# A change to a kernel

A Trainium2 kernel in Tile. Each change is traced through the code before it is run; then its result is given, and at the end why.

## The inputs

From the reference program:

~~~python
D_MODEL = 1024
BATCH = 1
SEQ = 1024
DEPTH = 1
DEC_BATCH = 1
DEC_SEQ = 1024
PAST_LEN = 128
HEAD_DIM = 64
A_HEADS = 8
A_KV = 2
B_HEADS = 8
B_KV = 2
A_WIDTH = A_HEADS * HEAD_DIM
B_WIDTH = B_HEADS * HEAD_DIM
WINDOW = 128
BLOCK = 128
N_META = 16
GRID_W = 64
ROPE_THETA = 10000.0
LN_EPS = 1e-5
RMS_EPS = 1e-6
NEG_INF = -1e30
ALPHA = (2.0 * DEPTH) ** 0.25
BETA = (8.0 * DEPTH) ** -0.25
IN_SPLITS = (A_HEADS * HEAD_DIM, A_KV * HEAD_DIM, A_KV * HEAD_DIM, A_WIDTH,
             B_HEADS * HEAD_DIM, B_KV * HEAD_DIM, B_KV * HEAD_DIM, B_WIDTH,
             D_MODEL, D_MODEL)
D_IN = sum(IN_SPLITS)
kernel_name = "hybrid_window_axial_gqa_encoder"
_drawn_inputs = setup_inputs
def setup_inputs(seed: int = 0) -> dict:
    key = jax.random.key(seed)
    ks = jax.random.split(key, 13)
    f32 = jnp.float32
    return {
        "x_prompt": jax.random.normal(ks[0], (BATCH, SEQ, D_MODEL), f32),
        "x_sample": jax.random.normal(ks[1], (DEC_BATCH, DEC_SEQ, D_MODEL), f32),
        "meta_tokens": jax.random.normal(ks[2], (N_META, D_MODEL), f32),
        "w_in": jax.random.normal(ks[3], (DEPTH, D_MODEL, D_IN), f32) * D_MODEL ** -0.5,
        "attn_a_sink": jax.random.normal(ks[4], (DEPTH, A_HEADS), f32) * 0.5,
        "q_norm_b": 1.0 + 0.02 * jax.random.normal(ks[5], (DEPTH, HEAD_DIM), f32),
        "k_norm_b": 1.0 + 0.02 * jax.random.normal(ks[6], (DEPTH, HEAD_DIM), f32),
        "w_branch_a": jax.random.normal(ks[7], (DEPTH, A_WIDTH, D_MODEL), f32) * (A_WIDTH ** -0.5 * BETA),
        "w_branch_b": jax.random.normal(ks[8], (DEPTH, B_WIDTH, D_MODEL), f32) * (B_WIDTH ** -0.5 * BETA),
        "w_out": jax.random.normal(ks[9], (DEPTH, D_MODEL, D_MODEL), f32) * (D_MODEL ** -0.5 * BETA),
        "ln_gain": 1.0 + 0.02 * jax.random.normal(ks[10], (DEPTH, D_MODEL), f32),
        "ln_bias": 0.02 * jax.random.normal(ks[11], (DEPTH, D_MODEL), f32),
    }
def setup_inputs(seed=0):
    import zlib
    import numpy as np
    out = dict(_drawn_inputs(seed))
    spreads = {}
    factors = {'meta_tokens': 8.0,
     'w_in': 4.794,
     'attn_a_sink': 8.0,
     'q_norm_b': 8.0,
     'k_norm_b': 8.0,
     'w_branch_a': 5.43,
     'w_branch_b': 8.0,
     'w_out': 4.8,
     'ln_gain': 2.919,
     'ln_bias': 2.83}
    for name, (base, spread) in spreads.items():
        noise = np.random.default_rng([zlib.crc32(name.encode()), seed]).standard_normal(out[name].shape)
        drawn = base * np.exp(spread * noise) if base else spread * noise
        out[name] = __import__('jax').numpy.asarray(drawn.astype(out[name].dtype))
    for name, factor in factors.items():
        out[name] = (out[name] * factor).astype(out[name].dtype)
    return out
~~~

## The kernel

This version passes the check below.

~~~python
from contextlib import ExitStack
import heapq
import math
import re
from types import SimpleNamespace
import numpy as np
import concourse.bass as bass
from concourse import mybir
from concourse._compat import with_exitstack
F32 = mybir.dt.float32
F32R = mybir.dt.float32r
BF16 = mybir.dt.bfloat16
I32 = mybir.dt.int32
AF = mybir.ActivationFunctionType
ALU = mybir.AluOpType
AX = mybir.AxisListType
PSUM = bass.MemoryType.PSUM
DRAM = bass.MemoryType.DRAM
P = 128
D = 1024
S = 1024
NT = S // P
KT = D // P
HD = 64
NH = 8
NKV = 2
G = 4
NM = 16
XF = 3
WF1 = 8
GSPLIT = 1
DELAY = {
    "pe": {"pe": 0.0, "act": 0.2, "dve": 0.2, "pool": 0.22, "dma": 0.2},
    "act": {"pe": 0.28, "act": 0.13, "dve": 0.15, "pool": 0.18, "dma": 0.18},
    "dve": {"pe": 0.26, "act": 0.13, "dve": 0.13, "pool": 0.16, "dma": 0.15},
    "pool": {"pe": 0.15, "act": 0.08, "dve": 0.09, "pool": 0.1, "dma": 0.15},
}
TABLES = {AF.Exp: "exp", AF.Tanh: "exp", AF.Sigmoid: "sigmoid"}
TABLE_LOAD = 1.28
DMA_ISSUE, DMA_START, DMA_DONE = 0.475, 1.1, 0.9
PB = (7, 3, 3)
KB = 5
BC, BR = 348, 116
NB = 3
OFF = (3, 3)
ROPE_TAGS = (("rq1", 1), ("rq2", 1), ("rqo", 2))
WSUB = (0, 1, 1, 1)
BOOST = {"rotate": 12, "silu": 12}
LN = (11.2, 18.0)
AT = ({"queries": 15.0, "scores": 8.0, "head": 1.0, "exps": 2.0, "part": 2.5},
      {"queries": 21.0, "scores": 6.0, "head": 4.0, "exps": 1.5, "part": 2.5})
ALPHA = 2.0 ** 0.25
SCALE = HD ** -0.5
NEG = -1e30
COL = {"qa": 0, "ka": 512, "za": 768, "qb": 1280, "kb": 1792, "zb": 2048, "ga": 2560, "gb": 3584}
def constants():
    def table(pos, dim):
        inv = (np.float32(10000.0) ** (-np.arange(0, dim, 2, dtype=np.float32) / np.float32(dim))).astype(np.float32)
        ang = pos.astype(np.float32)[:, None] * inv[None]
        return np.cos(ang), np.sin(ang)
    def ta(pos):
        c, s = table(pos, 64)
        return np.stack([np.concatenate([c, c], 1), np.concatenate([-s, s], 1)], 1)
    def tb(row, col):
        cr, sr = table(row, 32)
        cc, sc = table(col, 32)
        return np.stack([np.concatenate([cr, cr, cc, cc], 1), np.concatenate([-sr, sr, -sc, sc], 1)], 1)
    tok = np.arange(S)
    meta = np.arange(NM)
    tiles = lambda t: np.ascontiguousarray(t.reshape(NT, P, 2, HD).transpose(1, 0, 2, 3)).astype(np.float32)
    c = {}
    c["rope_a"] = tiles(ta(tok + NM))
    c["rope_b"] = tiles(tb(tok // 64, tok % 64))
    c["rope_ma"] = ta(meta).astype(np.float32)
    c["rope_mb"] = tb(meta - NM, meta - NM).astype(np.float32)
    m = np.zeros((P, 400), np.float32)
    q = np.arange(P)[:, None]
    k = np.arange(P)[None, :]
    m[:, 0:128] = np.where(k >= q, 0.0, -NEG)
    m[:, 272:400] = np.where(k <= q, 0.0, -NEG)
    c["mask"] = m
    c["ident"] = np.eye(P, dtype=np.float32)
    return c
class View:
    def __init__(self, buf, shape, dims, box, steps=()):
        self.buf, self.shape, self.dims, self.box, self.steps = buf, tuple(shape), dims, box, steps
    def _with(self, shape, dims, box, *step):
        return View(self.buf, shape, dims, box, self.steps + (step,))
    def __getitem__(self, idx):
        full = idx if isinstance(idx, tuple) else (idx,)
        full += (slice(None),) * (len(self.shape) - len(full))
        shape, dims, box = [], [], list(self.box)
        for i, n, r in zip(full, self.shape, self.dims):
            one = not isinstance(i, slice)
            l, h, _ = (i, i + 1, 1) if one else i.indices(n)
            if r is not None:
                box[r] = (box[r][0] + l, box[r][0] + h)
            if not one:
                shape.append(h - l)
                dims.append(r)
        return self._with(shape, dims, box, "__getitem__", (idx,), {})
    def rearrange(self, pattern, **sizes):
        left, right = (re.findall(r"\([^)]*\)|\S+", side) for side in pattern.split("->"))
        size, dim = dict(sizes), {}
        for group, n, r in zip(left, self.shape, self.dims):
            names = group.strip("()").split()
            known = [size[k] for k in names if k in size]
            for k in names:
                size.setdefault(k, n // math.prod(known))
                dim[k] = r if len(names) == 1 else None
        groups = [g.strip("()").split() for g in right]
        return self._with([math.prod(size[k] for k in g) for g in groups],
                          [dim[g[0]] if len(g) == 1 else None for g in groups], self.box, "rearrange", (pattern,), sizes)
    def bitcast(self, dtype):
        return self._with(self.shape, self.dims, self.box, "bitcast", (dtype,), {})
    def unsqueeze(self, i):
        put = lambda t, v: (*t[:i], v, *t[i:])
        return self._with(put(self.shape, 1), put(self.dims, None), self.box, "unsqueeze", (i,), {})
    def to_broadcast(self, shape):
        return self._with(shape, [None] * len(shape), self.box, "to_broadcast", (shape,), {})
    def real(self):
        ap = self.buf.real
        for name, a, k in self.steps:
            ap = getattr(ap, name)(*a, **k)
        return ap
class Buf:
    def __init__(self, make, space):
        self.make, self.space, self.real, self.uses, self.before, self.ring = make, space, None, [], (), None
        self.over, self.tag = False, None
class Op:
    def __init__(self, eng, name, a, k, cost, views):
        self.eng, self.name, self.a, self.k, self.cost, self.views = eng, name, a, k, cost, views
        self.deps, self.end, self.left, self.next, self.ready = {}, None, 0, [], 0.0
class Engine:
    def __init__(self, plan, real, name):
        self.plan, self.real, self.id = plan, real, name
    def __getattr__(self, name):
        return lambda *a, **k: self.plan.record(self, name, a, k)
class Plan:
    def __init__(self, nc):
        self.ops, self.rings, self.key = [], {}, 0.0
        self.engines = [Engine(self, e, n) for e, n in
                        ((nc.tensor, "pe"), (nc.scalar, "act"), (nc.vector, "dve"), (nc.gpsimd, "pool"), (nc.sync, "dma"))]
        self.free = {e.id: 0.0 for e in self.engines}
        self.bus, self.tables = 0.0, None
    def tile(self, pool, shape, dtype, tag=None, name=None, bufs=1, space="sbuf"):
        name = name or tag
        buf = Buf(lambda: pool.tile(shape, dtype, name=name, **({"tag": tag, "bufs": bufs} if tag else {})), space)
        if tag is None:
            buf.real = buf.make()
        else:
            ring = buf.ring = self.rings.setdefault((id(pool), tag), [])
            buf.tag = tag
            ring.append(buf)
            for o in ring[-1 - bufs:-bufs]:
                o.over = True
            buf.before = [u[0] for o in ring[-1 - bufs:-bufs] + ring[-2 - bufs:-1 - bufs] for u in o.uses]
        return View(buf, shape, range(len(shape)), [(0, n) for n in shape])
    def record(self, eng, name, a, k):
        outs = [k[n] for n in ("out", "accum_out") if n in k]
        if "out" not in k:
            outs.insert(0, a[0])
        views = [v for v in (*a, *k.values()) if isinstance(v, View)]
        op = Op(eng, name, a, k, self.price(eng.id, name, outs[0], views, k), views)
        op.key, op.tables = self.key, TABLES.get(k.get("func", a[2] if name == "activation" and len(a) > 2 else None))
        for v in views:
            assert not v.buf.over, "the slot of a tile is given away before its last use"
            w = any(v is o for o in outs)
            bank = v.buf.space == "psum"
            if w:
                op.deps.update(dict.fromkeys(v.buf.before))
            for d, box, dw in v.buf.uses:
                if d is not op and (bank and d.eng is not eng or (w or dw) and all(
                        l < y and x < h for (l, h), (x, y) in zip(v.box, box))):
                    op.deps[d] = None
        for v in views:
            v.buf.uses.append((op, v.box, any(v is o for o in outs)))
        self.ops.append(op)
    @staticmethod
    def price(eng, name, out, views, k):
        n = max(math.prod(v.shape[1:]) for v in views)
        o = math.prod(out.shape[1:])
        psum = any(v.buf.space == "psum" for v in views)
        if eng == "pe":
            return max(0.109, (o + 32) / 2400 + 0.0045)
        if eng == "act":
            extra = 0.095 * ("bias" in k) + 0.09 * ("accum_out" in k) + 0.12 * (out.shape[0] == 64 and len(out.shape) > 2)
            return (0.055 if psum else 0.095) + o / 1200 + extra
        if eng == "pool":
            return 0.06 + n / 960 if name == "affine_select" else 0.1 + n * 0.00217
        if eng == "dma":
            return math.prod(out.shape) * 4 / 360e3
        fast = not psum and (name == "tensor_copy" or name == "tensor_scalar" and n > 64)
        return 0.068 + n / (1920 if fast else 960)
    @staticmethod
    def delay(d, op):
        if d.eng.id == "dma":
            return DMA_DONE
        return DELAY[d.eng.id][op.eng.id]
    def issue(self):
        done = []
        wait = {e: [] for e in self.free}
        ready = {e: [] for e in self.free}
        for i, op in enumerate(self.ops):
            op.num = (op.key, i)
            for d in op.deps:
                if d.end is None:
                    d.next.append(op)
                    op.left += 1
                else:
                    op.ready = max(op.ready, d.end + self.delay(d, op))
            if not op.left:
                heapq.heappush(wait[op.eng.id], (op.ready, op.num))
        for _ in self.ops:
            t, e = min((self.free[e] if ready[e] else max(self.free[e], wait[e][0][0]), e)
                       for e in self.free if ready[e] or wait[e])
            while wait[e] and wait[e][0][0] <= t:
                heapq.heappush(ready[e], heapq.heappop(wait[e])[1])
            op = self.ops[heapq.heappop(ready[e])[1]]
            if op.tables not in (None, self.tables):
                self.tables = op.tables
                t += TABLE_LOAD
            self.free[e] = op.end = t + op.cost
            if e == "dma":
                self.free[e] = t + DMA_ISSUE
                op.end = self.bus = max(self.bus, t + DMA_START) + op.cost
            for n in op.next:
                n.ready = max(n.ready, op.end + self.delay(op, n))
                n.left -= 1
                if not n.left:
                    heapq.heappush(wait[n.eng.id], (n.ready, n.num))
            done.append(op)
        for op in done:
            for v in op.views:
                b = v.buf
                if b.real is None:
                    for o in b.ring[:b.ring.index(b) + 1]:
                        if o.real is None:
                            o.real = o.make()
            real = lambda v: v.real() if isinstance(v, View) else v
            getattr(op.eng.real, op.name)(*map(real, op.a), **{k: real(v) for k, v in op.k.items()})
        self.ops = []
@with_exitstack
def encoder(ctx, tc, d, out):
    plan = Plan(tc.nc)
    nc = SimpleNamespace(**dict(zip(("tensor", "scalar", "vector", "gpsimd", "sync"), plan.engines)))
    ctx.enter_context(tc.manual_schedule())
    dma = nc.sync.dma_start
    act = nc.scalar.activation
    tt = nc.vector.tensor_tensor
    ptt = nc.gpsimd.tensor_tensor
    mm = nc.tensor.matmul
    def pool(name, bufs, stack=ctx, space="sbuf", **k):
        if space != "sbuf":
            k["space"] = PSUM if space == "psum" else DRAM
        p = stack.enter_context(tc.tile_pool(name=name, bufs=bufs, **k))
        return SimpleNamespace(tile=lambda shape, dtype, tag=None, name=None, bufs=bufs: plan.tile(
            p, shape, dtype, tag, name, bufs, space))
    const = pool("const", 1)
    dram = pool("scratch", 1, space="dram")
    wp = pool("w", 1)
    xp = pool("x", 2)
    ps_b = pool("psb", 1, space="psum")
    def load(pool_, name, shape, src, **k):
        t = pool_.tile(shape, F32, name=name, **k)
        dma(t, src)
        return t
    ysc = [[dram.tile([P, 4, P], F32, name=f"ysc{b}_{i}") for i in range(2 * NT)] for b in range(2)]
    gsc = [[dram.tile([P, 512], F32, name=f"gsc{i}_{c}") for c in range(4)] for i in range(2 * NT)]
    xsc = [[dram.tile([P, KT, P], F32, name=f"xsc{i}_{e}") for e in range(2)] for i in range(2 * NT)]
    def misc():
        return bank("st", 2)
    def bank(tag, bufs, n=512):
        return ps_b.tile([P, n], F32, tag=tag, bufs=bufs)
    def rsqrt_steps(pool, x, n, rows, tag):
        y = pool.tile([P, n], F32, tag=tag + "y", name=tag + "y")[:rows]
        a = pool.tile([P, n], F32, tag=tag + "a", name=tag + "a")[:rows]
        ts, stt = nc.vector.tensor_scalar, nc.vector.scalar_tensor_tensor
        steps = [
            lambda: ts(out=y.bitcast(I32), in0=x.bitcast(I32), scalar1=1, scalar2=None, op0=ALU.logical_shift_right),
            lambda: ts(out=y.bitcast(I32), in0=y.bitcast(I32), scalar1=-1, scalar2=0x5F3759DF, op0=ALU.mult, op1=ALU.add),
        ]
        if n == 1:
            h = pool.tile([P, 1], F32, tag=tag + "h")[:rows]
            return y, steps + [lambda: ts(out=h, in0=x, scalar1=-0.5, scalar2=None, op0=ALU.mult)] + 3 * [
                lambda: stt(out=a, in0=y, scalar=h, in1=y, op0=ALU.mult, op1=ALU.mult),
                lambda: stt(out=y, in0=a, scalar=1.5, in1=y, op0=ALU.add, op1=ALU.mult),
            ]
        steps += 3 * [
            lambda: tt(out=a, in0=y, in1=y, op=ALU.mult),
            lambda: stt(out=a, in0=a, scalar=-0.5, in1=x, op0=ALU.mult, op1=ALU.mult),
            lambda: stt(out=y, in0=a, scalar=1.5, in1=y, op0=ALU.add, op1=ALU.mult),
        ]
        return y, steps
    def rsqrt(*args):
        y, steps = rsqrt_steps(*args)
        for step in steps:
            step()
        return y
    def weight(pool, src, kt, tag, sub=None):
        cols = src.shape[1]
        hi = pool.tile([P, kt, cols], F32R, tag=tag + "h")
        lo = pool.tile([P, kt, cols], F32R, tag=tag + "l")
        n = min(cols, 512)
        def piece(k, o):
            f = stage()
            dma(f, src[k * P:(k + 1) * P, o:o + n])
            act(hi[:, k, o:o + n], f, AF.Copy)
            (sub or tt)(out=lo[:, k, o:o + n], in0=f, in1=hi[:, k, o:o + n].bitcast(F32), op=ALU.subtract)
        return (hi, lo), [lambda k=k, o=o: piece(k, o) for o in range(0, cols, n) for k in range(kt)]
    def load_weight(*args, **k):
        w, pieces = weight(*args, **k)
        for piece in pieces:
            piece()
        return w
    def x_tile():
        return [xp.tile([P, KT, P], F32R, tag="x" + e) for e in "hl"]
    def load_x(src, x=None, k0=0, sub=None):
        hi, lo = x = x or x_tile()
        for k in range(0, src.shape[1], 4):
            f = xp.tile([P, 4, P], F32, tag="xf", bufs=XF)
            dma(f, src[:, k:k + 4])
            r = slice(k0 + k, k0 + k + 4)
            act(hi[:, r], f, AF.Copy)
            (sub or tt)(out=lo[:, r], in0=f, in1=hi[:, r].bitcast(F32), op=ALU.subtract)
        return x
    def keep_x(x, i):
        for t, o in zip(x, xsc[i]):
            dma(o, t.bitcast(F32))
    def kept_x(i):
        x = x_tile()
        for t, o in zip(x, xsc[i]):
            dma(t.bitcast(F32), o)
        return x
    def project(ps, x, w, kt, c0, n, start=True, stop=True):
        xh, xl = x
        wh, wl = w
        for k in range(kt):
            mm(ps, lhsT=xh[:, k], rhs=wh[:, k, c0:c0 + n], start=start and k == 0, stop=False)
            mm(ps, lhsT=xh[:, k], rhs=wl[:, k, c0:c0 + n], start=False, stop=False)
            mm(ps, lhsT=xl[:, k], rhs=wh[:, k, c0:c0 + n], start=False, stop=stop and k == kt - 1)
    def rope(pool, b, src, tab, nh, rows, tags):
        t1, t2, o = (pool.tile([P, nh, HD], F32, tag=tag, name="rope_" + tag, bufs=n)[:rows] for tag, n in tags)
        C, Sn = tab
        tt(out=t1, in0=src, in1=C.unsqueeze(1).to_broadcast([rows, nh, HD]), op=ALU.mult)
        nb, w = (1, 32) if b == 0 else (2, 16)
        s4 = src.rearrange("p h (b s w) -> p h b s w", b=nb, s=2)
        o4 = t2.rearrange("p h (b s w) -> p h b s w", b=nb, s=2)
        n4 = Sn.rearrange("p (b s w) -> p b s w", b=nb, s=2)
        for s in range(2):
            nb4 = n4[:, :, s].unsqueeze(1).to_broadcast([rows, nh, nb, w])
            tt(out=o4[:, :, :, s], in0=s4[:, :, :, 1 - s], in1=nb4, op=ALU.mult)
        if b:
            ptt(out=t1, in0=t1, in1=t2, op=ALU.add)
        def finish(rstd=None):
            if rstd is None:
                ptt(out=o, in0=t1, in1=t2, op=ALU.add)
            else:
                tt(out=o, in0=t1, in1=rstd.unsqueeze(2).to_broadcast([rows, nh, HD]), op=ALU.mult)
            return o
        return finish
    def rms_steps(pool, src, nh, rows, tag):
        sq = pool.tile([P, nh, HD], F32, tag=tag + "s", name=tag + "sq", bufs=1)[:rows]
        act(sq, src, AF.Square)
        ms = pool.tile([P, nh], F32, tag=tag + "ms", name=tag + "ms")[:rows]
        rstd, steps = rsqrt_steps(pool, ms, nh, rows, tag)
        steps = [lambda: nc.vector.reduce_sum(out=ms, in_=sq, axis=AX.X),
                 lambda: nc.vector.tensor_scalar(out=ms, in0=ms, scalar1=1.0 / HD, scalar2=1e-6, op0=ALU.mult, op1=ALU.add)] + steps
        return rstd, steps
    def w_in(c):
        return d["w_in"][:, c:c + 512]
    def gates(x, i, c, w, bank_, pool_, tag=("sg", 2), later=None):
        pg = bank(*bank_)
        project(pg, x, w, KT, 0, 512)
        sg = pool_.tile([P, 512], F32, tag=tag[0], name="sg", bufs=tag[1])
        def store(src=sg):
            act(sg, src, AF.Sigmoid)
            dma(gsc[i][c], sg)
        if later is None:
            store(pg)
        else:
            act(sg, pg, AF.Copy)
            later.append(store)
    GATE = [COL[n] + h for h in (0, 512) for n in ("ga", "gb")]
    ac_ctx, first = ExitStack(), ExitStack()
    ac = pool("ac", 1, ac_ctx)
    ws = pool("ws", 1, first)
    wk = pool("wk1", 2, first)
    stage = lambda: wk.tile([P, 512], F32, tag="wf", bufs=WF1)
    wkv, kv_pieces = weight(ws, d["wkv"], KT, "w2")
    x = x_tile()
    for k in (0, 4):
        load_x(d["xt"][0][:, k:k + 4], x, k)
        for piece in kv_pieces[k:k + 4]:
            piece()
    x1 = load_x(d["xt"][1])
    ident = load(const, "ident", [P, P], d["ident"])
    def rope_tile(b):
        return ac.tile([P, NT, 2, HD], F32, tag=f"rope{b}", bufs=1)
    def fold(o, src, g):
        rows, nt = src.shape[0], src.shape[1]
        ptt(out=o[:, :, 0], in0=src[:, :, 0], in1=g[:rows].unsqueeze(1).to_broadcast([rows, nt, HD]), op=ALU.mult)
        g4 = g[:rows].rearrange("p (b s w) -> p b s w", b=2, s=2)
        for t in range(nt):
            s4 = src[:, t, 1].rearrange("p (b s w) -> p b s w", b=2, s=2)
            o4 = o[:, t, 1].rearrange("p (b s w) -> p b s w", b=2, s=2)
            for s in range(2):
                ptt(out=o4[:, :, s], in0=s4[:, :, s], in1=g4[:, :, 1 - s], op=ALU.mult)
        return o
    gains = ac.tile([P, 2, HD], F32, name="gains")
    for i, n in enumerate(("qg", "kg")):
        dma(gains[:, i], d[n].to_broadcast([P, HD]))
    rope_a = rope_tile(0)
    dma(rope_a, d["rope_a"])
    rope_bk = rope_tile(1)
    dma(rope_bk, d["rope_b"])
    fold(rope_bk, rope_bk, gains[:, 1])
    scratch = lambda name, shape: [[dram.tile(shape, F32, name=f"{name}{b}{g}") for g in range(2)] for b in range(2)]
    kd = scratch("kd", [P, NKV, S])
    vd = scratch("vd", [S, NKV, P])
    vmd = dram.tile([NM, 2, NKV, P], F32, name="vmd")
    def keys_values(ps, rows, tabs, s1, vs):
        kps = [ps[:, b * 256:b * 256 + 128].rearrange("p (v e) -> p v e", v=NKV) for b in range(2)]
        vps = ps.rearrange("p (b c) -> p b c", b=2)[:, :, 128:256].rearrange("p b (v e) -> p b v e", v=NKV)
        rstd, steps = rms_steps(wk, kps[1], NKV, rows, "rq")
        rotated = [rope(wk, b, kps[b], tabs[b], NKV, rows, (ROPE_TAGS, (("ra1", 1), ("ra2", 1), ("rao", 2)))[b]) for b in range(2)]
        act(vs[:, :, :, 0:64], vps, AF.Copy)
        tt(out=vs[:, :, :, 64:128], in0=vps, in1=vs[:, :, :, 0:64].bitcast(F32), op=ALU.subtract)
        for step in steps:
            step()
        kd = [rotated[0](), rotated[1](rstd)]
        tr = bank("sx", 3)[:, 0:2 * P].rearrange("p (b t) -> p b t", b=2)[:, :, :rows]
        for b in range(2):
            nc.tensor.transpose(tr[:, b], kd[b].rearrange("p v e -> p (v e)"), ident[:rows, :rows])
        up, dn = slice(0, 64), slice(64, 128)
        act(s1[up, :, 0], tr[up], AF.Copy)
        act(s1[up, :, 1], tr[dn], AF.Copy)
        act(s1[dn, :, 1], tr[dn], AF.Copy)
        tt(out=s1[dn, :, 0], in0=tr[up], in1=s1[up, :, 0].bitcast(F32), op=ALU.subtract)
        tt(out=s1[dn, :, 1], in0=tr[dn], in1=s1[dn, :, 1].bitcast(F32), op=ALU.subtract)
    def meta():
        xm = xp.tile([P, KT, NM], F32, tag="xf", name="xm", bufs=XF)
        dma(xm, d["metat"])
        rope_m = [load(ac, "rope_ma", [NM, 1, 2, HD], d["rope_ma"].unsqueeze(1)),
                  load(ac, "rope_mb", [NM, 1, 2, HD], d["rope_mb"].unsqueeze(1))]
        fold(rope_m[1], rope_m[1], gains[:, 1])
        xm_ = [wk.tile([P, KT, NM], F32R, tag="xm" + e, bufs=1) for e in "hl"]
        nc.vector.tensor_copy(xm_[0], xm)
        tt(out=xm_[1], in0=xm, in1=xm_[0].bitcast(F32), op=ALU.subtract)
        psm = misc()[:NM]
        project(psm, xm_, wkv, KT, 0, 512)
        s1 = wk.tile([P, 2, NKV, P], F32R, tag="s1")[:, :, :, :NM]
        sv = wk.tile([P, 2, NKV, P], F32R, tag="sv")[:NM]
        keys_values(psm, NM, [(r[:, 0, 0], r[:, 0, 1]) for r in rope_m], s1, sv)
        nc.vector.tensor_copy(mk, s1[:, :, :, 0:NM].bitcast(F32))
        dma(vmd, sv.bitcast(F32))
    mk = ac.tile([P, 2, NKV, NM], F32R, name="mk")
    mask = ac.tile([P, 400], BF16, name="mask")
    nsink = ac.tile([P, NH], F32, name="nsink")
    def attention_constants():
        m = wk.tile([P, 512], F32, tag="sg", name="maskf")[:, 0:400]
        dma(m, d["mask"])
        nc.vector.tensor_copy(mask, m)
        dma(nsink, d["sink"].to_broadcast([P, NH]))
        nc.vector.tensor_scalar_mul(nsink, nsink, -1.0)
    wg = []
    w, late = {}, []
    wg[:] = [load_weight(p_, w_in(c), KT, tag) for p_, tag, c in ((ws, "w3", GATE[0]), (wp, "w1", GATE[1]))]
    for i in range(2 * NT):
        g, t = i // NT, i % NT
        nx = x
        ps = misc()
        keep_x(x, i)
        project(ps, x, wkv, KT, 0, 512)
        if i + 1 < 2 * NT:
            nx = load_x(d["xt"][i + 1]) if i else x1
        s1 = wk.tile([P, 2, NKV, P], F32R, tag="s1")
        sv = wk.tile([P, 2, NKV, P], F32R, tag="sv")
        keys_values(ps, P, [(r[:, t, 0], r[:, t, 1]) for r in (rope_a, rope_bk)], s1, sv)
        ts = slice(t * P, (t + 1) * P)
        for b in range(2):
            dma(kd[b][g][:, :, ts], s1[:, b].bitcast(F32))
            dma(vd[b][g][ts], sv[:, b].bitcast(F32))
        gates(x, i, 1, wg[1], ("o", 1), wk)
        if i == 2 * NT - 1:
            w[0, 1] = load_weight(wp, w_in(COL["za"]), KT, "w1")
        if i >= 2 * NT - 2:
            late.append(x)
        else:
            gates(x, i, 0, wg[0], ("pj", 1), wk)
        if i == 2:
            meta()
            attention_constants()
        if i == 4:
            w[0, 0] = load_weight(wp, w_in(COL["qa"]), KT, "w0")
        x = nx
    gates(late[0], 2 * NT - 2, 0, wg[0], ("pj", 1), wk)
    early = kept_x(0)
    gates(late[1], 2 * NT - 1, 0, wg[0], ("o", 1), wk)
    plan.issue()
    first.close()
    att = ExitStack()
    kvp = pool("kv", 3, att, reuse_waits="tile")
    wk = pool("wk", 2, att, reuse_waits="tile")
    stage = lambda: xp.tile([P, 4, P], F32, tag="xf", name="wf", bufs=XF).rearrange("p a b -> p (a b)")
    line = []
    def at(time, fn, boost=None):
        line.append((time, len(line), fn, BOOST.get(boost, 0.0)))
    chunks = {}
    def window(t):
        return max(t - 1, 0), min(t + 2, NT)
    def keys(b, c):
        if b:
            n = min(S - c * BC, BC)
            return [(False, c * BC, n)] + [(True, 0, NM)] * (c == NB - 1)
        lo, hi = window(c)
        return [(False, lo * P, (c + 1 - lo) * P), (True, 0, NM)] + [(False, (c + 1) * P, P)] * (hi > c + 1)
    def rows(b, c):
        return sum(n for *_, n in keys(b, c)) // (4 if b == 0 else 3) if b == 0 or c < NB - 1 else BR
    def chunk(b, g, e, c):
        if (b, g, e, c) not in chunks:
            at_ = 0
            if e:
                t = kvp.tile([P, 4, NKV, P], F32R, tag="v", name="v", bufs=4)
                r = rows(b, c)
                for meta_, i, m in keys(b, c):
                    while m:
                        j, o = divmod(at_, r)
                        k, w = (m // r * r, m // r) if o == 0 and m >= r else (min(m, r - o), 1)
                        src = vmd[0:NM, b] if meta_ else vd[b][g]
                        dst = t[o:o + k // w, j:j + w].bitcast(F32)
                        dma(dst, src[i:i + k].rearrange("(w p) v e -> p w v e", w=w))
                        at_, i, m = at_ + k, i + k, m - k
            else:
                t = kvp.tile([P, NKV, 400], F32R, tag="k", name="k", bufs=KB)
                for meta_, i, m in keys(b, c):
                    o = t[:, :, at_:at_ + m]
                    if meta_:
                        nc.gpsimd.tensor_copy(o, mk[:, b].bitcast(F32))
                    else:
                        dma(o.bitcast(F32), kd[b][g][:, :, i:i + m])
                    at_ += m
            chunks[b, g, e, c] = t
        return chunks[b, g, e, c]
    def block_proj(b, g, t, blk, t0, ln):
        ps = []
        def fetch():
            blk["x"] = early if (b, g, t) == (0, 0, 0) else kept_x(g * NT + t)
        def fill(which, i):
            if i == 0:
                ps.append(bank("o" if which and (b, g, t) == (0, 0, 0) else "pj", 1))
            xh, xl = blk["x"]
            wh, wl = w[b, which]
            mm(ps[-1], lhsT=xh[:, i], rhs=wh[:, i], start=i == 0, stop=False)
            mm(ps[-1], lhsT=xh[:, i], rhs=wl[:, i], start=False, stop=False)
            mm(ps[-1], lhsT=xl[:, i], rhs=wh[:, i], start=False, stop=i == KT - 1)
        def rotate():
            q3 = ps[0].rearrange("p (h e) -> p h e", h=NH)
            if b:
                blk["rstd"], blk["steps"] = rms_steps(wk, q3, NH, P, "rq")
            blk["rot"] = rope(wk, b, q3, (rqs[b][:, t, 0], rqs[b][:, t, 1]), NH, P, ROPE_TAGS)
        def rotated():
            blk["q"] = blk["rot"](blk.get("rstd")).rearrange("p h e -> p (h e)")
        def silu():
            z = blk["z"] = wk.tile([P, 512], F32, tag="z", name="z")
            act(z, ps[1], AF.Tanh, scale=0.5)
            nc.vector.scalar_tensor_tensor(out=z, in0=z, scalar=1.0, in1=ps[1], op0=ALU.add, op1=ALU.mult)
        at(t0 - 0.7 * ln, fetch, ("fetch", b))
        for k in range(KT):
            at(t0 + 0.5 + k * (ln * 0.7 - 0.5) / KT, lambda k=k: fill(0, k), ("fillq", b))
            at(t0 + ln + 0.2 + k * ln * 0.8 / KT, lambda k=k: fill(1, k), ("fillz", b))
        at(t0 + ln * 0.7 + 0.1, rotate, "rotate")
        if b:
            for i in range(13):
                at(t0 + ln * 0.7 + 1.0 + 0.35 * i, lambda i=i: blk["steps"][i](), ("rotated", b))
            at(t0 + ln * 0.7 + 6.0, rotated, ("rotated", b))
        else:
            at(t0 + ln * 0.7 + 0.5, rotated, ("rotated", b))
        at(t0 + ln + ln * 0.8 + 0.2, silu, "silu")
    up, dn = slice(0, 64), slice(64, 128)
    def queries(kvh, blk, s):
        tr = bank("tr", 1).rearrange("p (c q) -> p c q", c=4)[:, 0:2]
        for c in range(2):
            nc.tensor.transpose(tr[:, c], blk["q"][:, (2 * kvh + c) * P:(2 * kvh + c + 1) * P], ident)
        q1 = s["q1"] = wk.tile([P, 512], F32R, tag="q1", name="q1", bufs=3)
        q2 = s["q2"] = wk.tile([P, 512], F32R, tag="q2", name="q2", bufs=3)
        nc.gpsimd.memset(q2[dn].bitcast(F32), 0.0)
        q1p = q1.rearrange("p (c s q) -> p c s q", c=2, s=2)
        q2p = q2.rearrange("p (c s q) -> p c s q", c=2, s=2)
        act(q1p[up, :, 0], tr[up], AF.Copy, scale=-SCALE)
        act(q1p[dn, :, 1], tr[dn], AF.Copy, scale=-SCALE)
        act(q1p[dn, :, 0], tr[up], AF.Copy, scale=-SCALE)
        act(q1p[up, :, 1], tr[dn], AF.Copy, scale=-SCALE)
        for i, r in enumerate((up, dn)):
            nc.vector.scalar_tensor_tensor(out=q2p[up, :, i], in0=tr[r], scalar=-SCALE, in1=q1p[r, :, i].bitcast(F32),
                                           op0=ALU.mult, op1=ALU.subtract)
    def gather(s):
        o4 = s["o"].rearrange("p (a s q) -> p a s q", a=2, s=2)
        oc = wk.tile([P, 2, P], F32, tag="oc", name="oc", bufs=1)
        yu = s["yu"] = wk.tile([P, 2, P], F32, tag="yu", name="yu", bufs=1)
        act(oc[up], o4[dn, :, 0], AF.Copy)
        act(oc[dn], o4[up, :, 1], AF.Copy)
        tt(out=yu[up], in0=o4[up, :, 0], in1=oc[up], op=ALU.add)
        tt(out=yu[dn], in0=o4[dn, :, 1], in1=oc[dn], op=ALU.add)
    def scale_z(kvh, blk, s):
        rs = s["rs"][:, :, 0]
        nc.vector.reciprocal(rs, rs)
        zr = s["zr"] = wk.tile([P, G, HD], F32, tag="zr", name="zr", bufs=1)
        ptt(out=zr, in0=blk["z"].rearrange("p (h e) -> p h e", h=NH)[:, kvh * G:(kvh + 1) * G],
            in1=rs.unsqueeze(2).to_broadcast([P, G, HD]), op=ALU.mult)
    def gate(b, g, t, kvh, s):
        tr = bank("tr", 1)
        for c in range(2):
            nc.tensor.transpose(tr[:, c * P:(c + 1) * P], s["zr"][:, 2 * c:2 * c + 2].rearrange("p h e -> p (h e)"), ident)
        y = wk.tile([P, 2, P], F32, tag="y", name="y")
        nc.vector.scalar_tensor_tensor(out=y, in0=tr[:, 0:256].rearrange("p (c q) -> p c q", c=2), scalar=0.5,
                                       in1=s["yu"], op0=ALU.mult, op1=ALU.mult)
        dma(ysc[b][g * NT + t][:, 2 * kvh:2 * kvh + 2], y)
    def unit(b, g, t, kvh, blk, t0, ln):
        cs = list(range(NB)) if b else [t]
        n = [sum(m for *_, m in keys(b, c)) for c in cs]
        r = rows(b, t if b == 0 else 0)
        np_ = [-(-m // r) for m in n]
        parts = [(i, j) for i, m in enumerate(np_) for j in range(m)]
        m0 = 0 if t > 0 else P
        heads = slice(kvh * G, (kvh + 1) * G)
        s = {"p": {}, "part": {}}
        def scores(h):
            if h == 0:
                s["mn"] = wk.tile([P, G, NB], F32, tag="mn", name="mn", bufs=4)
                s["nb"] = wk.tile([P, G], F32, tag="nb", name="nb", bufs=4)
                s["rs"] = wk.tile([P, G, NB], F32, tag="rs", name="rs", bufs=4)
            s["sx", h] = []
            for i, c in enumerate(cs):
                sx = bank("sx", 3)[:, 0:n[i]]
                s["sx", h].append(sx)
                k = chunk(b, g, 0, c)[:, kvh, 0:n[i]]
                for q in "q1", "q2":
                    mm(sx, lhsT=s[q][:, h * P:(h + 1) * P], rhs=k, start=q == "q1", stop=q == "q2")
            for i, sx in enumerate(s["sx", h]):
                mn = s["mn"][:, h, i:i + 1]
                if b:
                    nc.vector.tensor_reduce(out=mn, in_=sx, op=ALU.min, axis=AX.X)
                else:
                    p = s["p"][h, 0] = wk.tile([P, 400], F32, tag=f"p{h if h < 3 else kvh}", name="p", bufs=PB[0])
                    nc.vector.tensor_tensor_reduce(
                        out=p[:, 0:n[i]], in0=sx, in1=mask[:, m0:m0 + n[i]], op0=ALU.add, op1=ALU.min,
                        scale=1.0, scalar=3e38, accum_out=mn)
        def shift(h):
            mn, nb, stt = s["mn"], s["nb"], nc.vector.scalar_tensor_tensor
            if b:
                stt(out=nb[:, h:h + 1], in0=mn[:, h, 0:1], scalar=mn[:, h, 1:2], in1=mn[:, h, 2:3], op0=ALU.min, op1=ALU.min)
            elif h == 1 or h == 3:
                hs = slice(h - 1, h + 1)
                tt(out=nb[:, hs], in0=mn[:, hs, 0], in1=nsink[:, kvh * G + h - 1:kvh * G + h + 1], op=ALU.min)
        def exps(h):
            for i, sx in enumerate(s["sx", h]):
                if b:
                    s["p"][h, i] = wk.tile([P, 400], F32, tag=f"p{i}", name="p", bufs=PB[0])
                p = s["p"][h, i][:, 0:n[i]]
                act(p, sx if b else p, AF.Exp, scale=-1.0, bias=s["nb"][:, h:h + 1], accum_out=s["rs"][:, h, i:i + 1])
        def sinks():
            se = wk.tile([P, G], F32, tag="se", name="se")
            ptt(out=se, in0=s["nb"], in1=nsink[:, heads], op=ALU.subtract)
            act(se, se, AF.Exp)
            ptt(out=s["rs"][:, :, 0], in0=s["rs"][:, :, 0], in1=se, op=ALU.add)
        def sums():
            for i in (1, 2):
                ptt(out=s["rs"][:, :, 0], in0=s["rs"][:, :, 0], in1=s["rs"][:, :, i], op=ALU.add)
        def part(k):
            i, j = parts[k]
            m = min(r, n[i] - j * r)
            st = bank("st", 2)[0:m]
            for h in range(G):
                nc.tensor.transpose(st[:, h * P:(h + 1) * P], s["p"][h, i][:, j * r:j * r + m], ident)
            ph = wk.tile([P, 512], F32R, tag="ph", name="ph", bufs=PB[1])[0:m]
            pl = wk.tile([P, 512], F32R, tag="pl", name="pl", bufs=PB[2])[0:m]
            s["part"][k] = ph, pl
            act(ph, st, AF.Copy)
            tt(out=pl, in0=st, in1=ph.bitcast(F32), op=ALU.subtract)
        def values(k):
            if k == 0:
                s["o"] = bank("o", 1)
            i, j = parts[k]
            m = min(r, n[i] - j * r)
            v = chunk(b, g, 1, cs[i])[0:m, j, kvh]
            for e, p in enumerate(s["part"][k]):
                mm(s["o"], lhsT=v, rhs=p, start=k + e == 0, stop=k + e == len(parts))
        T = AT[b]
        at(t0 - T["queries"], lambda: queries(kvh, blk, s), ("queries", b))
        for h in range(G):
            th = t0 - T["scores"] - T["head"] * (G - 1 - h)
            at(th, lambda h=h: scores(h), ("scores", b))
            at(th + 1.0, lambda h=h: shift(h), ("shift", b))
            at(th + T["exps"] + (0 if b or h % 2 else T["head"]), lambda h=h: exps(h), ("exps", b))
        at(t0 - T["scores"] + 4.0, sums if b else sinks, ("sums", b))
        slot = ln / len(parts)
        for k in range(len(parts)):
            at(t0 + k * slot - T["part"], lambda k=k: part(k), ("part", b))
            at(t0 + k * slot, lambda k=k: values(k), ("values", b))
        at(t0 + ln - slot + 0.45, lambda: gather(s), ("gather", b))
        at(t0 + ln + 2.4, lambda: scale_z(kvh, blk, s), ("scale_z", b))
        at(t0 + ln + 5.0, lambda: gate(b, g, t, kvh, s), ("gate", b))
    rope_bq = rope_tile(1)
    dma(rope_bq, d["rope_b"])
    fold(rope_bq, rope_bq, gains[:, 0])
    rqs = [rope_a, rope_bq]
    def weight_b(i, t0):
        c = COL[("qb", "zb")[i]]
        pieces = []
        def piece(k):
            if k == 0:
                w[1, i], pieces[:] = weight(wp, w_in(c), KT, f"w{i}", (None, ptt)[WSUB[i]])
            pieces[k]()
        for k in range(KT):
            at(t0 + 0.9 * k, lambda k=k: piece(k))
    clock, last = 0.0, LN[0]
    for b in range(2):
        for g in range(2):
            for t in range(NT):
                blk = {}
                ln = LN[b or g == 1 and t == NT - 1]
                block_proj(b, g, t, blk, clock - min(3, 2.6 + 0.2 * t if b > g else 3) * last, last)
                for kvh in range(NKV):
                    unit(b, g, t, kvh, blk, clock + kvh * ln, ln)
                if (b, g) == (0, 1) and t == NT - 2:
                    weight_b(0, clock - 3.0)
                    weight_b(1, clock + 2 * ln - 11)
                nb, ng = (b, g + 1) if g == 0 else (b + 1, 0)
                if nb < 2 and t == NT - 1:
                    for e in range(2):
                        for c in range(NB if nb else 2):
                            at(clock + ln * ((0, 0.1, 1), (0, 1.4, 1.75))[e][c], lambda e=e, c=c, nb=nb, ng=ng: chunk(nb, ng, e, c))
                clock, last = clock + 2 * ln, ln
    for time, _, fn, boost in sorted(line, key=lambda e: e[:2]):
        plan.key = time - boost
        fn()
    plan.key = 1e6
    raw = []
    wg = [load_weight(wp, w_in(GATE[2 + i]), KT, f"w{i}", (None, ptt)[WSUB[2 + i]]) for i in range(2)]
    x = kept_x(0)
    for i in range(2 * NT):
        nx = kept_x(i + 1) if i + 1 < 2 * NT else None
        for c in range(2):
            if i <= GSPLIT:
                gates(x, i, 2 + c, wg[c], ("pj", 1), wk, (ROPE_TAGS + (("rqs", 1),))[2 * i + c], raw)
            else:
                gates(x, i, 2 + c, wg[c], ("st", 2), wk)
        x = nx
        if i == GSPLIT:
            plan.key = 2e6
            for store in raw:
                store()
            plan.issue()
            att.close()
            ac_ctx.close()
            wd = pool("wd", 1, reuse_waits="tile")
            wk = pool("wk3", 2, reuse_waits="tile")
            stage = lambda: wk.tile([P, 512], F32, tag="wf", bufs=4)
            wb = [weight(wd, d[n], 4, n) for n in ("wba", "wbb")]
            lnp = [wk.tile([P, D], F32, name=n, bufs=1) for n in ("ln_gain", "ln_bias")]
            pieces = [p for _, ps in wb for p in ps]
            wb = [u for u, _ in wb]
        if i > GSPLIT:
            for p in pieces[:2]:
                p()
            pieces = pieces[2:]
    for p in pieces:
        p()
    wo = [load_weight(wp, d["w_out"][:, c * 512:(c + 1) * 512], KT, f"w{c}") for c in range(2)]
    for t, n in zip(lnp, ("ln_gain", "ln_bias")):
        dma(t, d[n].to_broadcast([P, D]))
    def load_y(i):
        y = x_tile()
        for b in range(2):
            load_x(ysc[b][i], y, 4 * b)
        sg = wk.tile([P, 4, 512], F32, tag="sg")
        for c in range(4):
            dma(sg[:, c], gsc[i][c])
        return y, sg
    nxt = load_y(0)
    for i in range(2 * NT):
        y, sg = nxt
        mh, ml = (wk.tile([P, KT, P], F32R, tag="m" + e, bufs=1) for e in "hl")
        xr = wk.tile([P, D], F32, tag="xr")
        us = [bank("pj", 1), bank("o", 1), bank("sx", 3), bank("sx", 3)]
        for c in range(4):
            half, b = c // 2, c % 2
            project(us[c], [t[:, 4 * b:4 * b + 4] for t in y], wb[b], 4, half * 512, 512)
        for c in range(4):
            tt(out=sg[:, c], in0=us[c], in1=sg[:, c], op=ALU.mult)
        if i + 1 < 2 * NT:
            nxt = load_y(i + 1)
        dma(xr, d["xtok"][i * P:(i + 1) * P])
        for half in range(2):
            m = sg[:, 2 * half]
            ptt(out=m, in0=m, in1=sg[:, 2 * half + 1], op=ALU.add)
            tr = bank("tr", 1) if half else bank("sx", 3)
            for c in range(4):
                nc.tensor.transpose(tr[:, c * P:(c + 1) * P], m[:, c * P:(c + 1) * P], ident)
            r = slice(4 * half, 4 * half + 4)
            tr = tr.rearrange("p (c q) -> p c q", c=4)
            act(mh[:, r], tr, AF.Copy)
            tt(out=ml[:, r], in0=tr, in1=mh[:, r].bitcast(F32), op=ALU.subtract)
        stats = wk.tile([P, 2, 6], F32, tag="stats")
        for c in range(2):
            pw = misc()
            project(pw, (mh, ml), wo[c], KT, 0, 512)
            xc = xr[:, c * 512:(c + 1) * 512]
            nc.vector.scalar_tensor_tensor(out=xc, in0=xc, scalar=ALPHA, in1=pw, op0=ALU.mult, op1=ALU.add)
            nc.vector.bn_stats(out=stats[:, c], in_=xc)
        mv = wk.tile([P, 2], F32, tag="mv")
        nc.vector.bn_aggr(out=mv, in_=stats)
        nc.vector.tensor_scalar(out=mv[:, 1:2], in0=mv[:, 1:2], scalar1=1e-5, scalar2=None, op0=ALU.add)
        stt = nc.vector.scalar_tensor_tensor
        stt(out=xr, in0=xr, scalar=mv[:, 0:1], in1=lnp[0], op0=ALU.subtract, op1=ALU.mult)
        rstd = rsqrt(wk, mv[:, 1:2], 1, P, "ln")
        for c in range(2):
            cs = slice(c * 512, (c + 1) * 512)
            stt(out=xr[:, cs], in0=xr[:, cs], scalar=rstd, in1=lnp[1][:, cs], op0=ALU.mult, op1=ALU.add)
            dma(out[i // NT][0, (i % NT) * P:(i % NT + 1) * P, cs], xr[:, cs])
    plan.issue()
_OUTS = [((1, 1024, 1024), "float32"), ((1, 1024, 1024), "float32")]
def kernel(**inputs):
    import concourse.bacc as _bacc
    import concourse.tile as _tile
    from concourse import mybir as _mybir
    from concourse.bass_utils import run_bass_kernel_spmd as _run
    a = {n: np.asarray(v) for n, v in inputs.items()}
    xs = np.concatenate([a["x_prompt"][0], a["x_sample"][0]], 0)
    arrs = {
        "xt": xs.reshape(2 * NT, P, KT, P).transpose(0, 3, 2, 1),
        "xtok": xs,
        "metat": a["meta_tokens"].reshape(NM, KT, P).transpose(2, 1, 0),
        "w_in": a["w_in"][0],
        "wkv": np.concatenate([a["w_in"][0][:, c:c + 256] for c in (COL["ka"], COL["kb"])], 1),
        "sink": a["attn_a_sink"],
        "qg": a["q_norm_b"],
        "kg": a["k_norm_b"],
        "wba": a["w_branch_a"][0],
        "wbb": a["w_branch_b"][0],
        "w_out": a["w_out"][0],
        "ln_gain": a["ln_gain"],
        "ln_bias": a["ln_bias"],
        **constants(),
    }
    nc = _bacc.Bacc("TRN2", target_bir_lowering=False, num_devices=1)
    arrays, args = {}, {}
    for name, v in arrs.items():
        v = np.ascontiguousarray(v)
        arrays[f"in_{name}_dram"] = v
        args[name] = nc.dram_tensor(f"in_{name}_dram", v.shape, _mybir.dt.from_np(v.dtype), kind="ExternalInput").ap()
    outs = []
    for i, (shape, dtype) in enumerate(_OUTS):
        dt = _mybir.dt.from_np(np.dtype(dtype))
        outs.append(nc.dram_tensor(f"out_{i}_dram", shape, dt, kind="ExternalOutput").ap())
    with _tile.TileContext(nc) as tc:
        encoder(tc, args, outs)
    r = _run(nc, [arrays], core_ids=[0])
    return tuple(r.results[0][f"out_{i}_dram"] for i in range(len(_OUTS)))
~~~

## The check

Each version is built for the chip and then run in the instruction-level simulator with its race detector on. The run must end, and the outputs must be finite and agree with the reference within bounds. A version can fail by a data race, a semaphore race, a deadlock, NaN or inf, wrong values, a read of memory that it has not written, or a refusal by the build. The simulator fills memory that was never written with NaN and refuses most reads of bytes that still belong to an earlier tile. Tile gives a tile its slot at its first write; tiles of one tag take their slots in the order in which the code first writes them, while other ready work may be reordered; a deadlock over slots is found when the kernel is built. The race detector takes semaphore waits and drains, with what follows from them, as order. Queue order serves between TensorE's matmuls and transposes, except in the row-tile case below; on another engine it does not order a compute instruction's write after an earlier compute instruction's read, whatever the distance. It also counts as data races, when nothing orders them, two engines on one PSUM bank and 32-partition quadrant, reads included; two matmuls from different row tiles of one tiling mode into one bank and quadrant; and two Pool instructions in which different Q7 cores both read or both write the same 16 partitions, the cores being counted from each operand's start partition. A wait on an engine's compute instruction covers its earlier compute instructions. Most reads of SBUF or PSUM bytes last written under another tensor's name are refused, padding included.

## Change 1, to the kernel above

~~~diff
--- before.py
+++ after.py
@@ -45,10 +45,11 @@
 OFF = (3, 3)
 ROPE_TAGS = (("rq1", 1), ("rq2", 1), ("rqo", 2))
 WSUB = (0, 1, 1, 1)
-BOOST = {"rotate": 12, "silu": 12}
+BOOST = {"rotate": 12, "silu": 12, ("fillq", 0): -1.4, ("fillq", 1): 3.7, ("fillz", 0): -3.9, ("fillz", 1): 4.15, ("values", 0): -0.1,
+         ("values", 1): -1.8}
 LN = (11.2, 18.0)
-AT = ({"queries": 15.0, "scores": 8.0, "head": 1.0, "exps": 2.0, "part": 2.5},
-      {"queries": 21.0, "scores": 6.0, "head": 4.0, "exps": 1.5, "part": 2.5})
+AT = ({"queries": 22.0, "scores": 8.0, "head": 0.7, "exps": 1.85, "part": 2.5},
+      {"queries": 22.2, "scores": 6.0, "head": 4.25, "exps": 4.05, "part": 1.65})
 ALPHA = 2.0 ** 0.25
 SCALE = HD ** -0.5
 NEG = -1e30
@@ -693,7 +694,7 @@
             at(th, lambda h=h: scores(h), ("scores", b))
             at(th + 1.0, lambda h=h: shift(h), ("shift", b))
             at(th + T["exps"] + (0 if b or h % 2 else T["head"]), lambda h=h: exps(h), ("exps", b))
-        at(t0 - T["scores"] + 4.0, sums if b else sinks, ("sums", b))
+        at(t0 - T["scores"] + T["exps"] + 0.5, sums if b else sinks, ("sums", b))
         slot = ln / len(parts)
         for k in range(len(parts)):
             at(t0 + k * slot - T["part"], lambda k=k: part(k), ("part", b))
~~~

### Trace

1. Inventory of the diff.
   - `BOOST` gains keys for fillq, fillz and values. They enter only `plan.key = time - boost`.
   - `AT` moves the queries, head, exps and part times. This touches rings q1/q2 (3), sx (3), p0..p2 (7), ph/pl (3), k (5), mn/nb/rs (4) and banks st (2) and tr.
   - `sums`/`sinks` move from t0-scores+4 to t0-scores+exps+0.5, touching rs, nb and se.
   - No shape, pool or instruction changes.

2. Can a boost reorder dependent work? The calls are made by `sorted(line, key=lambda e: e[:2])`, on unboosted time. `record` takes its dependencies in that call order, and `issue` releases an op only when `n.left` reaches 0. Boost therefore picks only among ready ops. Accumulating matmuls of one bank overlap in box, so they stay chained. Dependencies always point backward in record order, which leaves no cycle. The lookup accepts both strings and tuples.

3. Do queries now run before `blk["q"]` exists?
   - b=0: the block starts at clock-33.6, `rotated` is at -33.6+7.84+0.5 = -25.26, and queries are at -22.
   - b=1, g=0, t=0: the block starts at clock-46.8, `rotated` is at -28.2, and queries are at -22.2. At t=1 `rotated` is at -31.8, and for a plain b=1 block at -35.4.
   - Unit (0,1,7) has last=11.2, so again -25.26 before -22.
   
   The q is present each time.

4. Is a q1/q2 slot given away early? Unit n+3 allocates at t0+33.6-22 = t0+11.6 for b=0 and t0+31.8 for b=1. Last reads are in scores(3), at t0-8 or t0-6. The assertion on `over` stays quiet. At the 0-to-1 transition the spacing is 18, which is looser.

5. b=0 order within a unit. scores(h) fall at -10.1, -9.4, -8.7 and -8.0. shift(1) is at -8.4 and shift(3) at -7.0. exps(0) and exps(1) are at -7.55, exps(2) and exps(3) at -6.15. Each pair follows its shift, so nb is written first. sinks at -5.65 follows all exps; the first part is at -2.5. The sx reads for b=0 lie inside `scores`, so that ring is safe.

6. b=1 is tighter, since one head takes all three sx banks. scores are at -18.75, -14.5, -10.25 and -6. exps are at -14.7, -10.45, -6.2 and -1.95. Each exps is recorded 0.2 before the next scores. The next unit's scores(0) is at 18-18.75 = -0.75, after -1.95. Shifts come one unit after scores. sums at -1.45 follows exps(3); part(0) at -1.65 also follows it. No missing `s["p"]` key and no premature `over`.

7. p rings with `PB[0]` = 7. For b=1 there are four tiles per tag per unit, so head 0's tile dies at the next unit's h=3 allocation, t0+18-1.95 = t0+16.05. There are nine parts with slot 2. p2's last part, k=8, is at t0+16-1.65 = t0+14.35, and p1's is at t0+8.35. Margin is 1.7. Head 1 dies a unit later. Into b=1, the last b=0 unit's final part is at t0+11, while seven later tiles of one tag come well after. For ph/pl, part(k+3) comes at 2k+4.35, past values(k) at 2k.

8. Key chunks at group change. With t=7 at clock c and ln=18, `chunk` for k is preset at c, c+1.8 and c+18, but the next group's scores(0) now runs at c+17.25. Is chunk 2 missing? No: `if (b, g, e, c) not in chunks` builds it on demand, with the fill recorded before the matmuls. In (1,0) to (1,1) this sixth tile retires old k0, whose last read is scores(3) of kvh 1 at c+18-6 = c+12. That fits. Value chunk times are unchanged.

9. Remaining rings. mn/nb/rs live from about t0-10.1 to t0+13.6 for b=0 and from t0-18.75 to t0+20.4 for b=1; the fourth successor allocates at t0+34.7 and t0+53.25. yu, oc, zr, z, o, pj and weights keep their record times; queries and gate use tr wholly within one call.

10. First-write order against slots: `buf.before` names users of the replaced tile and the one before it. Bank tags with bufs=1 are therefore strictly serial, so delayed fillz or values cannot open two groups in one bank. For deeper rings adjacent swaps find both slots released; wider swaps rest on Tile's slot handling, which the printed lines do not show.

11. Forecast: this looks like a retiming whose data edges are rebuilt from record order. The riskiest new access is the b=1 sx bank reuse by scores(h+1), 0.2 after exps(h). It is closed by the sorted order with `op.deps.update(dict.fromkeys(v.buf.before))`. A pass is expected, with small doubt left to slot reordering.

Verdict before the run: it passes the check (chance of passing: 90 in 100).

### Result

The version passed the check. It also gave the right result on a Trainium2 chip.

## Why change 1 passed

A near version read memory that it had not written, or went out of bounds:

~~~text
RuntimeError: Attempt to read data for sbuf tensor rs_7534 (id: 1246) accessed memory that's potentially conflicting with
  - rs_6908 (line 149, id: 1123)
~~~

From that version to this one:

~~~diff
--- before.py
+++ after.py
@@ -695,5 +695,5 @@
             at(th + 1.0, lambda h=h: shift(h), ("shift", b))
             at(th + T["exps"] + (0 if b or h % 2 else T["head"]), lambda h=h: exps(h), ("exps", b))
-        at(t0 - T["scores"] + 4.0, sums if b else sinks, ("sums", b))
+        at(t0 - T["scores"] + T["exps"] + 0.5, sums if b else sinks, ("sums", b))
         slot = ln / len(parts)
         for k in range(len(parts)):
~~~

The easiest break is `sums`, which reads `rs[:, :, 0]`, `rs[:, :, 1]` and `rs[:, :, 2]` for all four heads. Those bytes come from `accum_out=s["rs"][:, h, i:i + 1]` in `exps`. `Plan.record` builds dependencies in call order and never tests that a read follows a write, so the `at` times alone decide.

With the new `AT[1]`, exps(3) is called at t0-6+4.05 = t0-1.95. `at(t0 - T["scores"] + T["exps"] + 0.5, ...)` puts `sums` at t0-1.45, half a unit later. For b=0, exps(3) is at t0-6.15 and `sinks` at t0-5.65.

The near version kept `+ 4.0`. Its `sums` is called at t0-2.0, 0.05 before exps(3), so head 3's row of the new `rs` tile is read while it still holds an earlier tile's bytes. The message names exactly that conflict, rs_7534 against rs_6908; the reader is likely the `ptt` in `sums`, since the b=0 `sinks` at t0-4.0 is still late enough. In the code, exps(3) would then overwrite head 3's column 0, leaving only its first chunk's sum (not run on a chip). The old times were safe: exps(3) at t0-4.5, `sums` at t0-2.0. The rule comes from the code and the message.

The trace in hindsight. The forecast was right. Step 6 decided it: "sums at -1.45 follows exps(3)", with exps(3) at -1.95; step 5 did the same for `sinks`. Recounted, the times in steps 3 to 9 hold, among them -25.26, -28.2, 14.35 against 16.05, c+17.25 and 53.25. Step 11 ranked the reuse of the sx banks as the riskiest access, and by recorded times that gap, 0.2, is indeed smaller than the 0.5 between exps(3) and `sums`; but the near version's run failed at `sums` on `rs`, where the order was reversed, and the trace had already closed that access. Step 10 rested partly on Tile's slot handling, which it marked as not shown. The pass settles that doubt for this build's schedule only.

To carry over. When recorded call times are retuned and dependencies follow call order, recompute for each branch the time of every reader against its last producer, above all where a reader has a fixed offset while the producer's offset is a changed parameter.
